# A change to a kernel

A Trainium2 kernel in raw Bass. Each change is traced through the code before it is run; then its result is given, and at the end why.

## The inputs

From the reference program:

~~~python
D_MODEL = 1024
BATCH = 1
SEQ = 128
DEPTH = 2
DEC_BATCH = 1
DEC_SEQ = 512
PAST_LEN = 128
GRID_W = 64
HEAD_DIM = 64
N_HEADS = 8
N_KV_HEADS = 2
ATTN_WIDTH = N_HEADS * HEAD_DIM
KV_WIDTH = N_KV_HEADS * HEAD_DIM
POOL_WIDTH = D_MODEL - ATTN_WIDTH
POOL_WINDOWS = (2, 4, 8, 16)
N_POOL_GROUPS = 4
POOL_GROUP_DIM = POOL_WIDTH // N_POOL_GROUPS
IN_WIDTH = ATTN_WIDTH + 2 * KV_WIDTH + POOL_WIDTH
D_FF = 2816
CONV_WIDTH = 3
Q_BLOCK = 128
ROPE_THETA = 10000.0
EPS = 1e-6
N_MOD = 6
kernel_name = 'hybrid_attn_pool_diffusion_trunk'
_drawn_inputs = setup_inputs
def setup_inputs(seed: int = 0) -> dict:
    key = jax.random.key(seed)
    ks = jax.random.split(key, 24)
    nrm = jax.random.normal
    f32 = jnp.float32
    d = D_MODEL
    return {
        'x_prompt': nrm(ks[0], (BATCH, SEQ, d), f32),
        'x_sample': nrm(ks[1], (DEC_BATCH, DEC_SEQ, d), f32),
        'cache_k': nrm(ks[2], (DEC_BATCH, DEPTH, PAST_LEN, N_KV_HEADS, HEAD_DIM), f32),
        'cache_v': nrm(ks[3], (DEC_BATCH, DEPTH, PAST_LEN, N_KV_HEADS, HEAD_DIM), f32),
        'c': nrm(ks[4], (DEC_BATCH, d), f32),
        'c_ctx': nrm(ks[5], (d,), f32),
        'w_mod': nrm(ks[6], (DEPTH, d, N_MOD * d), f32) * (0.5 * d ** -0.5),
        'b_mod': nrm(ks[7], (DEPTH, N_MOD * d), f32) * 0.01,
        'norm1_g': 1.0 + 0.05 * nrm(ks[8], (DEPTH, d), f32),
        'w_in': nrm(ks[9], (DEPTH, d, IN_WIDTH), f32) * d ** -0.5,
        'q_norm_g': 1.0 + 0.05 * nrm(ks[10], (DEPTH, HEAD_DIM), f32),
        'k_norm_g': 1.0 + 0.05 * nrm(ks[11], (DEPTH, HEAD_DIM), f32),
        'w_pool': nrm(ks[12], (DEPTH, N_POOL_GROUPS, POOL_GROUP_DIM, POOL_GROUP_DIM), f32) * POOL_GROUP_DIM ** -0.5,
        'pool_scale': 1.0 + 0.05 * nrm(ks[13], (DEPTH, POOL_WIDTH), f32),
        'w_out': nrm(ks[14], (DEPTH, d, d), f32) * d ** -0.5,
        'norm2_g': 1.0 + 0.05 * nrm(ks[15], (DEPTH, d), f32),
        'w_up': nrm(ks[16], (DEPTH, d, 2 * D_FF), f32) * d ** -0.5,
        'conv_w': nrm(ks[17], (DEPTH, CONV_WIDTH, 2 * D_FF), f32) * CONV_WIDTH ** -0.5,
        'conv_b': nrm(ks[18], (DEPTH, 2 * D_FF), f32) * 0.01,
        'w_down': nrm(ks[19], (DEPTH, D_FF, d), f32) * D_FF ** -0.5,
        'final_norm_g': 1.0 + 0.05 * nrm(ks[20], (d,), f32),
    }
def setup_inputs(seed=0):
    import zlib
    import numpy as np
    out = dict(_drawn_inputs(seed))
    spreads = {}
    factors = {'cache_k': 8.0,
     'cache_v': 6.665,
     'b_mod': 3.696,
     'q_norm_g': 8.0,
     'pool_scale': 3.926,
     'conv_b': 8.0}
    for name, (base, spread) in spreads.items():
        noise = np.random.default_rng([zlib.crc32(name.encode()), seed]).standard_normal(out[name].shape)
        drawn = base * np.exp(spread * noise) if base else spread * noise
        out[name] = __import__('jax').numpy.asarray(drawn.astype(out[name].dtype))
    for name, factor in factors.items():
        out[name] = (out[name] * factor).astype(out[name].dtype)
    return out
~~~

## The kernel

This version passes the check below. Parts that the changes do not touch are left out, as marked.

~~~python
from contextlib import ExitStack
import numpy as np
import concourse.bass as bass
from concourse import mybir
F32 = mybir.dt.float32
F32R = mybir.dt.float32r
ALU = mybir.AluOpType
ACT = mybir.ActivationFunctionType
AX_X = mybir.AxisListType.X
P = 128
HALF = P // 2
QUAD = 32
# ... lines 13 to 16 left out
PAD = max(WINDOWS) // 2
def ds(start, size):
    return bass.ds(start, size)
def shape_constants(n_prompt, n_sample, head_dim):
    ident = np.eye(P, dtype=np.float32)
# ... lines 22 to 38 left out
    return np.concatenate([
        ident, block, ones, np.cos(angle), (np.sin(angle) * sign),
        np.broadcast_to(edges.reshape(1, -1), (P, edges.size)), fold], axis=1).astype(np.float32)
def build(nc, x_prompt, x_sample, cache_k, cache_v, c, c_ctx, w_mod, b_mod, norm1_g, w_in,
          q_norm_g, k_norm_g, w_pool, pool_scale, w_out, norm2_g, w_up, conv_w, conv_b,
          w_down, final_norm_g, consts, y_prompt, y_sample, new_k, new_v):
    DEPTH, D, IN_WIDTH = w_in.shape
    TP, TS = x_prompt.shape[1], x_sample.shape[1]
    T = TP + TS
    HALF_T = T // 2
    PAST = cache_k.shape[2]
    HD = cache_k.shape[4]
    KV = cache_k.shape[3] * HD
    NPOOL = w_pool.shape[1]
    AW = D - NPOOL * P
    NH = AW // HD
    GRP = NH // cache_k.shape[3]
    FF = w_down.shape[1]
    NK = D // P
    NT = T // P
    NQ = AW // P
    NF = FF // P
    NG = 2
    FG = NF // NG
    N_MOD = 6
    SCALE = float(HD) ** -0.5
    assert TP == P and TS % P == 0 and KV == P and PAST == P and NF % NG == 0 and HALF_T % 2 == 0
    SEG = ((0, 0, TP), (1, TP, T))
# ... lines 67 to 74 stand in the diff
        return L * PER_LAYER
    def tile_out(L):
        return tile_in(L) + N_IN
    def tile_up(L, g):
        return tile_out(L) + N_OUT + g * PER_GROUP
    def tile_down(L, g):
        return tile_up(L, g) + 2 * FG
    THIRD = [t + 2 for L in range(DEPTH) for t in (tile_in(L), tile_up(L, 0))]
    BLOCKS = [1, 0] + list(range(2, NT))
    UNITS = [(b, h) for b in BLOCKS for h in range(NH)]
    NU = len(UNITS)
    with ExitStack() as ctx:
        def sb(name, shape, dt=F32, at=ctx):
            return at.enter_context(nc.sbuf_tensor(name, shape, dt))
        def sem(name):
            return ctx.enter_context(nc.semaphore(name))
# ... lines 91 to 99 left out
        ident, head_ones, ones = (cst[:, i * P:(i + 1) * P] for i in range(3))
        cos, sin = (cst[:, 3 * P + i * TS:3 * P + (i + 1) * TS] for i in range(2))
# ... lines 102 to 108 left out
        wp = sb("wp", [P, NPOOL, P])
        past = sb("past", [P, 2, P])
        val = sb("val", [P, NT, P])
        k_out = sb("k_out", [P, P])
        sq = sb("sq", [P, 2, T])
        ssum = sb("ssum", [P, T])
        v_feat = sb("v_feat", [P, T])
# ... lines 116 to 119 left out
        with ExitStack() as inputs:
            in_hi = sb("in_hi", [P, NK, T], F32R, at=inputs)
            in_lo = sb("in_lo", [P, NK, T], F32R, at=inputs)
# ... lines 123 to 130 left out
            with ExitStack() as own:
# ... lines 132 to 140 left out
                U_P, U_S = PAD, TP + 2 * PAD
# ... lines 142 to 154 left out
        pair = [ctx.enter_context(nc.psum_tensor(f"pair{i}", [P, 2 * 512], F32)) for i in range(4)]
        LIN0 = 512 - HALF_T
        lin = [pair[i][:, LIN0:LIN0 + T] for i in range(4)]
        MODP = 832
        V_BMOD, V_CONVB, V_N1, V_N2, V_PS, V_QG, V_KG = (0, 0), (0, 48), (0, 92), (0, 100), (0, 108), (0, 112), (0, 113)
        V_TAP = ((1, 0), (1, NF * 2), (2, 0))
        V_FIN = (2, 44)
        N_ROWS = (114, 88, 52)
        assert 2 * NF == 44 and NK == 8
        def v(L, place, i, n=1):
            return vec[:, L, place[0], ds(place[1] + i, n)]
# ... lines 166 to 172 left out
        s_lin, s_free = sem("lin_done"), sem("lin_free")
        s_gain, s_mfirst = sem("gain_ready"), sem("first_used")
        s_mraw = [sem(f"mod_loaded{i}") for i in range(2)]
        s_macc, s_mred, s_mod = sem("mod_accumulated"), sem("mod_reduced"), sem("mod_ready")
# ... lines 177 to 183 left out
        s_vf, s_vt, s_val, s_pkt, s_pk = sem("v_copied"), sem("v_transposed"), sem("values_ready"), sem("past_transposed"), sem("past_key_ready")
        s_kt, s_kout = sem("new_key_transposed"), sem("new_key_copied")
        s_past, s_wp = sem("past_loaded"), sem("w_pool_loaded")
        s_out = sem("outputs_written")
        s_upad, s_u, s_tree, s_tstep, s_pooled = sem("pads_cleared"), sem("u_ready"), sem("window_sums"), sem("tree_step"), sem("pooled")
        s_pm, s_phi, s_plo = sem("pool_mixed"), sem("pool_hi"), sem("pool_lo")
# ... lines 190 to 192 left out
        s_pt, s_pte, s_o, s_ohi, s_olo = sem("prob_transposed"), sem("prob_t_ready"), sem("head_done"), sem("o_hi"), sem("o_lo")
# ... lines 194 to 199 left out
        w_up_v = [w_up[L].rearrange("(k p) n -> p k n", p=P) for L in range(DEPTH)]
        w_down_v = [w_down[L].rearrange("(k p) n -> p k n", p=P) for L in range(DEPTH)]
        def unit(C, k):
            return (C - 2) * NK + k
        def mlp_chunks(L, g):
            first = L * N_MOD + 5 + 3 * g
# ... lines 206 to 211 stand in the diff
            return rq[:, sign, at:at + 1]
        def up_result(g, j, s):
            return lin[2 + s if g == 0 and isinstance(j, int) and j == 1 else s]
        def e_of(n):
            return E_TILE.index(n) if n in E_TILE else None
        def upd_out(L):
# ... lines 218 to 221 left out
        def _(sp):
# ... lines 223 to 226 left out
            def load_mod(C, k, s):
                if C is None:
# ... lines 229 to 237 left out
            def load_in(L, n):
                load_w(tile_in(L) + n, n % 2, w_in_v[L][:, :, IN_COLUMN[n]:IN_COLUMN[n] + P], NK)
            def load_out(L, m):
                load_w(tile_out(L) + m, m % 2, w_out_v[L][:, :, m * P:(m + 1) * P], NK)
            sp.dma_start(ident, consts[:, 0:P]).then_inc(s_const0, 16)
# ... lines 243 to 259 left out
            sp.dma_start(xin[:, 1:NT, :], x_sample[0].rearrange("(t p) d -> p t d", p=P)).then_inc(s_x, 16)
# ... lines 261 to 267 left out
            for L in range(DEPTH):
                if L > 0:
                    sp.wait_ge(s_o, L * NU)
                sp.dma_start(past[:, 0, :], cache_k[0, L].rearrange("t h d -> t (h d)")).then_inc(s_past, 16)
                sp.dma_start(past[:, 1, :], cache_v[0, L].rearrange("t h d -> t (h d)")).then_inc(s_past, 16)
                sp.dma_start(wp[:, :, :], w_pool[L].rearrange("g c d -> c g d")).then_inc(s_wp, 16)
# ... lines 274 to 305 left out
                for g in range(NG):
                    A, B, C = mlp_chunks(L, g)
# ... lines 308 to 338 left out
            for b in range(NT):
                sp.wait_ge(s_yn, b + 1)
                dst = y_prompt[0] if b == 0 else y_sample[0, (b - 1) * P:b * P, :]
                sp.dma_start(dst, yout[:, b, :]).then_inc(s_out, 16)
            sp.wait_ge(s_out, 16 * (NT + 2 * DEPTH))
        @block.gpsimd
        def _(pool):
# ... lines 346 to 363 left out
            for L in range(DEPTH):
                if L > 0:
                    pool.wait_ge(s_lin, tile_in(L))
# ... lines 367 to 376 left out
                for g in range(NPOOL):
                    pool.wait_ge(s_u, 2 * (L * NPOOL + g + 1))
                    src, lo, hi = u[:, g, :], 0, U_W
                    for r in range(g + 1):
# ... lines 381 to 383 left out
                        if r == 0 and L * NPOOL + g > 0:
                            pool.wait_ge(s_pooled, L * NPOOL + g)
# ... lines 386 to 392 left out
                    for s, (at, n) in enumerate(((U_P, TP), (U_S, TS))):
                        for e_, a0 in enumerate((at, at + n - PAD)):
                            pool.tensor_tensor(src[:, a0:a0 + PAD], src[:, a0:a0 + PAD], edge[:, g, s, e_, :],
                                               ALU.mult).then_inc(s_tree, 1)
                for e in range(NE):
                    E = L * NE + e
# ... lines 399 to 402 left out
                    pool.tensor_tensor(rope[:, 1, :], rope[:, 0, :], sin, ALU.mult).then_inc(s_rp, 1)
                    pool.tensor_tensor(tgt, tgt, cos, ALU.mult).then_inc(s_rp, 1)
# ... lines 405 to 409 left out
                for g in range(NG):
                    def gate(j, L=L, g=g):
# ... lines 412 to 414 left out
                        pool.tensor_tensor(silu_a[:, :], silu_a[:, :], conv[:, 1, :], ALU.mult).then_inc(s_act, 1)
# ... lines 416 to 418 left out
                        pool.tensor_tensor(act_lo[:, j, :], silu_a[:, :], act_hi[:, j, :].bitcast(F32),
                                           ALU.subtract).then_inc(s_alo, 1)
# ... lines 421 to 426 left out
        def _(act_e):
            def hi(n, s, nk):
# ... lines 429 to 431 left out
                act_e.activation(w_hi[:, s, 0:nk, :], w_raw[:, s, 0:nk, :], ACT.Copy).then_inc(s_whi, 1)
            def slot_loads(n, s):
                return n // 2 + 1 if isinstance(n, int) else (n - s) // 2 + 1
            def hi_third(n, nk, w):
                act_e.wait_ge(s_raw[0], 16 * slot_loads(n, 0))
                act_e.activation(w[:, 0:nk, :], w_raw[:, 0, 0:nk, :], ACT.Copy).then_inc(s_whi, 1)
            def hi_at(base, i, s, nk):
                act_e.wait_ge(s_raw[s], 16 * (i + (base // 2 + 1)))
                act_e.wait_ge(s_lin, 2 * i + (base + s - 1))
                act_e.activation(w_hi[:, s, 0:nk, :], w_raw[:, s, 0:nk, :], ACT.Copy).then_inc(s_whi, 1)
# ... lines 442 to 448 left out
            def std(i):
                act_e.wait_ge(s_stat, i + 1)
                act_e.activation(rtok[:, :], pair[3][:, 0:NT], ACT.Sqrt, bias=eps[:, 0:1], scale=1.0 / D).then_inc(s_sd, 1)
            def norm(i, L, which):
                std(i)
                act_e.wait_ge(s_mod, L * N_MOD + 3 * which + 1)
# ... lines 455 to 460 left out
            act_e.activation(cond[:, :, :].rearrange("p a b -> p (a b)"), pair[2][0:P, 0:2 * NK], ACT.Silu).then_inc(s_cond, 1)
# ... lines 462 to 466 left out
            for k in range(NK):
                act_e.wait_ge(s_xt, k + 1)
                act_e.activation(x[:, k, :], pair[2 + k % 2][:, 0:T], ACT.Copy).then_inc(s_xe, 1)
# ... lines 470 to 476 left out
            for L in range(DEPTH):
                norm(2 * L, L, 0)
                hi_third(tile_in(L) + 2, NK, w_third_in)
                def k_std():
                    act_e.wait_ge(s_qst, L * NE + 1)
                    act_e.activation(k_rstd[:, :], lin[3], ACT.Sqrt, bias=eps[:, 0:1], scale=1.0 / HD).then_inc(s_qsd, 1)
                def q_std():
                    act_e.wait_ge(s_qst, (L + 1) * NE)
                    act_e.activation(rq[:, 0, :], pair[3][:, 0:NQ * NT * 2], ACT.Sqrt, bias=eps[:, 1:2],
                                     scale=1.0 / (HD * SCALE ** 2)).then_inc(s_qsd, 1)
                def q_hi(e):
                    act_e.wait_ge(s_qk, L * NE + e + 1)
                    for i in range(2):
                        a = i * HALF
                        act_e.activation(q_st[a:a + HALF, 2 * (e - 1) + i, :], qk[a:a + HALF, e % 3, :],
                                         ACT.Copy).then_inc(s_qs_hi, 1)
                for n in range(N_IN):
                    N = tile_in(L) + n
                    act_e.wait_ge(s_lin, N + 1)
                    e = e_of(n)
                    if e is not None:
                        E = L * NE + e
# ... lines 499 to 502 left out
                        act_e.activation(sq[:, E % 2, :], lin[n % 2], ACT.Square).then_inc(s_qsq, 1)
                        if e == 3:
                            act_e.wait_ge(s_kn, L + 1)
                        elif e > 3:
                            act_e.wait_ge(s_qs, 2 * (L * NQ + e - 3))
                        if e == 0:
                            act_e.activation(qk[:, 0, :], lin[n % 2], ACT.Copy).then_inc(s_free, 1)
                        else:
                            act_e.activation(qk[:, e % 3, :], lin[n % 2], ACT.Copy, scale=v(L, V_QG, 0)).then_inc(s_free, 1)
                    elif n == IN_V:
# ... lines 513 to 530 stand in the diff
                            for a in (g * HALF, (1 - g) * HALF):
# ... lines 532 to 556 stand in the diff
                            act_e.wait_ge(s_pt, un - 2)
                        act_e.activation(prob[i % 3][:, 0:nkeys], lin[i % 2][:, 0:nkeys], ACT.Exp,
                                         bias=small[:, i % 3, 0:1], scale=rq_of(0, i),
                                         accum_out=small[:, i % 3, 1:2]).then_inc(s_exp, 1)
                    if 2 <= i < NU + 2:
                        j = i - 2
                        nkeys = P if UNITS[j][0] == 0 else T
                        act_e.wait_ge(s_pt, L * NU + j + 1)
# ... lines 565 to 570 stand in the diff
                        act_e.wait_ge(s_o, L * NU + (pos + 1) * NH)
                        act_e.activation(in_hi[:, 0:NQ, b * P:(b + 1) * P], o_bank(pos), ACT.Copy).then_inc(s_ohi, 1)
                up = tile_up(L, 0)
                out = tile_out(L)
                for m in range(N_OUT):
                    N = out + m
                    act_e.wait_ge(s_lin, N + 1)
# ... lines 578 to 580 left out
                act_e.preload_act_table(ACT.Silu)
                for g in range(NG):
                    def up_iter(j, nxt, nk, L=L, g=g):
                        n = (L * NG + g) * FG + j
                        base = tile_up(L, g)
                        for s in range(2):
# ... lines 587 to 592 left out
                            act_e.activation(conv[:, s, :], up_result(g, j, s), ACT.Identity, bias=v(L, V_CONVB, s * NF + g * FG + j),
                                             scale=v(L, V_TAP[1], s * NF + g * FG + j)).then_inc(s_ctr, 1)
# ... lines 595 to 612 left out
                    for m in range(NK):
# ... lines 614 to 617 left out
                        if g == NG - 1:
                            squares(2 * L + 2, upd_down(L, g) + m + 1, m)
                            if L == DEPTH - 1:
                                if m >= 2:
                                    act_e.wait_ge(s_yt, m - 1)
                                act_e.activation(yf[:, m % 2, :], x[:, m, :], ACT.Copy,
                                                 scale=v(0, V_FIN, m)).then_inc(s_y, 1)
            std(2 * DEPTH)
        @block.vector
        def _(dve):
            def y_copy(m):
                dve.wait_ge(s_yt, m + 1)
                dve.tensor_copy(yout[:, :, m * P:(m + 1) * P],
                                pair[2 + m % 2][:, 0:T].rearrange("p (t c) -> p t c", t=NT)).then_inc(s_ye, 1)
            def o_low(L, pos):
                b = BLOCKS[pos]
                dve.wait_ge(s_ohi, L * NT + pos + 1)
                dve.tensor_tensor(in_lo[:, 0:NQ, b * P:(b + 1) * P], o_bank(pos),
                                  in_hi[:, 0:NQ, b * P:(b + 1) * P].bitcast(F32), ALU.subtract).then_inc(s_olo, 1)
            def lo(n, s, nk):
                dve.wait_ge(s_whi, n + 1)
                if isinstance(n, int) and n in THIRD:
                    dve.wait_ge(s_lin, n - 1)
                    w = w_third_in if n % PER_LAYER == 2 else w_third
                    dve.tensor_tensor(w_lo[:, s, 0:nk, :], w_raw[:, s, 0:nk, :], w[:, 0:nk, :].bitcast(F32),
                                      ALU.subtract).then_inc(s_wlo, 1)
                    return
                dve.tensor_tensor(w_lo[:, s, 0:nk, :], w_raw[:, s, 0:nk, :], w_hi[:, s, 0:nk, :].bitcast(F32),
                                  ALU.subtract).then_inc(s_wlo, 1)
# ... lines 647 to 651 left out
            def mod_unit_at(C, k, s, half, first, conds=(0, 1)):
# ... lines 653 to 657 left out
                for ci in conds:
                    if first:
                        dve.tensor_scalar(mod_acc[:, ci, :], mod_raw[:, s, :], cond[:, ci, 0:1], None,
                                          ALU.mult).then_inc(s_macc, 1)
                    else:
                        dve.wait_ge(s_macc, 2 * k + (2 * unit(C, 0) + ci - 1))
                        dve.scalar_tensor_tensor(out=mod_acc[:, ci, :], in0=mod_raw[:, s, :],
                                                 scalar=cond[:, ci, ds(k, 1)], in1=mod_acc[:, ci, :],
                                                 op0=ALU.mult, op1=ALU.add).then_inc(s_macc, 1)
# ... lines 667 to 675 left out
            def mod_finish(C):
                if C is None:
                    return
                L, ch = C // N_MOD, C % N_MOD
                if C < 2:
                    dve.wait_ge(s_mfirst, NK)
                    for ci in range(2):
                        sums = pair[C][:, :].rearrange("p (j i r) -> p i j r", j=NK, i=2)[:, ci, :, 0]
                        ins = dve.tensor_tensor(mod[:, L, ch, ci, :], sums, v(L, V_BMOD, ch * NK, NK), ALU.add)
                else:
                    dve.wait_ge(s_mred, C - 1)
                    for r in range(P // QUAD):
                        rows_ = slice(r * QUAD, (r + 1) * QUAD)
                        sums = pair[2][rows_, MODP:MODP + 2 * D // QUAD].rearrange("p (i k r) -> p i k r", i=2, r=P // QUAD)
                        bias = vec[rows_, L, V_BMOD[0], V_BMOD[1] + ch * NK:V_BMOD[1] + (ch + 1) * NK]
                        ins = dve.tensor_tensor(mod[rows_, L, ch, :, :], sums[:, :, :, r],
                                                bias.rearrange("p (o k) -> p o k", o=1).to_broadcast([QUAD, 2, NK]), ALU.add)
                ins.then_inc(s_mod, 1)
                if ch % 3 == 1:
                    dve.wait_ge(s_mod, C + 1)
                    for ci in range(2):
                        ins = dve.scalar_tensor_tensor(out=gain[:, L, ch // 3, ci, :], in0=mod[:, L, ch, ci, :],
                                                       scalar=1.0, in1=v(L, (V_N1, V_N2)[ch // 3], 0, NK),
                                                       op0=ALU.add, op1=ALU.mult)
                    ins.then_inc(s_gain, 1)
            def norm(i, L, which):
# ... lines 702 to 705 left out
                for k in range(NK + 1):
                    if k < NK:
                        for ci, a, b in SEG:
                            if k >= 2:
                                dve.wait_ge(s_h, 2 * (i * NK + k - 2) + 1 + ci)
                            dve.scalar_tensor_tensor(out=norm_t[:, k % 2, a:b], in0=x[:, k, a:b],
                                                     scalar=gain[:, L, which, ci, k:k + 1], in1=lin[3][:, a:b],
                                                     op0=ALU.mult, op1=ALU.mult).then_inc(s_nt, 1)
                    if k > 0:
                        for ci, a, b in SEG:
                            dve.wait_ge(s_hhi, 2 * (i * NK + k - 1) + 1 + ci)
                            dve.scalar_tensor_tensor(out=in_lo[:, k - 1, a:b], in0=norm_t[:, (k - 1) % 2, a:b],
                                                     scalar=mod[:, L, 3 * which, ci, k - 1:k],
                                                     in1=in_hi[:, k - 1, a:b].bitcast(F32),
                                                     op0=ALU.add, op1=ALU.subtract).then_inc(s_h, 1)
# ... lines 721 to 732 left out
            for L in range(DEPTH):
                norm(2 * L, L, 0)
                def k_norm():
# ... lines 736 to 738 left out
                    dve.wait_ge(s_free, L * (N_IN - NPOOL) + 1)
                    for d, a, b in ((keys[:, 0:TP], 0, TP), (keys[:, TP + PAST:], TP, T)):
                        ins = dve.scalar_tensor_tensor(out=d, in0=qk[:, 0, a:b], scalar=v(L, V_KG, 0),
                                                       in1=k_rstd[:, a:b], op0=ALU.mult, op1=ALU.mult)
                    ins.then_inc(s_kn, 1)
                    dve.wait_ge(s_kn, L + 1)
                def q_recip():
                    dve.wait_ge(s_qsd, 2 * L + 2)
                    dve.reciprocal(rq[:, 0, :], rq[:, 0, :]).then_inc(s_qrs, 1)
                    dve.wait_ge(s_qrs, 2 * L + 2)
                    dve.tensor_scalar(rq[:, 1, :], rq[:, 0, :], -1.0, None, ALU.mult).then_inc(s_nrq, 1)
                def shuffle(e):
                    E = L * NE + e
                    if e > 0:
                        dve.wait_ge(s_free, L * (N_IN - NPOOL) + E_TILE[e] - IN_K + 1)
                    if E > 0:
                        dve.wait_ge(s_rp, 2 * E)
                    latent = keys[:, TP + PAST:] if e == 0 else qk[:, e % 3, TP:T]
                    dve.stream_shuffle(rope[:, 0, :], latent, [(i + 16) % 32 for i in range(32)]).then_inc(s_shuf, 1)
                def q_low(e):
                    for i in range(2):
                        a, o = i * HALF, (1 - i) * HALF
                        dve.wait_ge(s_qs_hi, 2 * (L * NQ + e - 1) + i + 1)
                        dve.tensor_tensor(q_st[o:o + HALF, 2 * (e - 1) + i, :], qk[a:a + HALF, e % 3, :],
                                          q_st[a:a + HALF, 2 * (e - 1) + i, :].bitcast(F32),
                                          ALU.subtract).then_inc(s_qs, 1)
                def window_end(g):
                    dve.wait_ge(s_tree, 4 * (L * NPOOL + g + 1))
                    for at, n in ((U_P, TP), (U_S, TS)):
                        ins = dve.scalar_tensor_tensor(out=u[:, g, at:at + n], in0=tree[:, g % 2, at:at + n],
# ... lines 769 to 779 stand in the diff
                    dve.wait_ge(s_lin, N + 1)
                    if n < NPOOL:
                        if n == 0:
                            dve.wait_ge(s_upad, 3 * (L + 1))
                        src = lin[2 if n == 2 else n % 2]
# ... lines 785 to 818 stand in the diff
                        nkeys = P if UNITS[i][0] == 0 else T
                        dve.wait_ge(s_s, un + 1)
                        dve.tensor_reduce(small[:, i % 3, 3:4], lin[i % 2][:, 0:nkeys], AX_X, ALU.max).then_inc(s_max, 1)
                        dve.wait_ge(s_max, un + 1)
                        if i >= 3:
                            dve.wait_ge(s_exp, un - 2)
                        if i == 0:
                            dve.wait_ge(s_nrq, L + 1)
                        dve.tensor_tensor(small[:, i % 3, 0:1], small[:, i % 3, 3:4], rq_of(1, i), ALU.mult)\
                           .then_inc(s_neg, 1)
                    if i > 0:
                        un, j = L * NU + i - 1, (i - 1) % 3
                        nkeys = P if UNITS[i - 1][0] == 0 else T
                        dve.wait_ge(s_exp, un + 1)
                        dve.reciprocal(small[:, j, 2:3], small[:, j, 1:2]).then_inc(s_rec, 1)
# ... lines 834 to 841 stand in the diff
                        k = i // 4 - 1
                        mod_unit(3, k, k % 2, (i % 4 // 2,))
                    if L == 0 and i == 4 + 4 * NK:
                        mod_part_sums(3)
                o_low(L, NT - 1)
                for m in range(N_OUT):
                    N = tile_out(L) + m
                    if m == 0:
                        dve.wait_ge(s_mod, L * N_MOD + 3)
                    residual(N, m % 2, L, 2, m)
                    lo(N + 2, m % 2, NK)
                    if L == 0 and m == 1:
                        mod_finish(3)
# ... lines 855 to 859 left out
                    if L == 0 and m == NK - 1:
                        mod_finish(4)
                norm(2 * L + 1, L, 1)
                for g in range(NG):
                    base = tile_up(L, g)
                    A, B, C = mlp_chunks(L, g)
                    def up_iter(j, nxt, nk, chunk=None, j0=0, L=L, g=g, base=base):
                        n = (L * NG + g) * FG + j
                        for s in range(2):
                            dve.wait_ge(s_ctr, 2 * n + s + 1)
                            tap = 4 * (2 * n + s)
                            for r, (t, sh) in enumerate(((0, -1), (2, 1))):
                                for ci, a, b in SEG:
# ... lines 873 to 875 left out
                                    ins = dve.scalar_tensor_tensor(
                                        out=conv[:, s, d0:d1], in0=up_result(g, j, s)[:, d0 + sh:d1 + sh],
                                        scalar=v(L, V_TAP[t], s * NF + g * FG + j), in1=conv[:, s, d0:d1],
                                        op0=ALU.mult, op1=ALU.add).then_inc(s_tap, 1)
# ... lines 880 to 899 left out
                    dve.wait_ge(s_mod, (L + 1) * N_MOD)
# ... lines 901 to 918 left out
            for b in range(NT):
                dve.tensor_scalar(yout[:, b, :], yout[:, b, :], rtok[:, b:b + 1], None, ALU.mult).then_inc(s_yn, 1)
        @block.tensor
        def _(pe):
# ... lines 923 to 930 left out
            def linear(n, s, nk, rhs_hi, rhs_lo, dst=None, wait_k=None, order=None):
                pe.wait_ge(s_wlo, n + 1)
                order = list(order or range(nk))
                for k in order:
                    if wait_k is not None:
                        wait_k(k)
                    ins = split_matmul(lin[s] if dst is None else dst, s, k, rhs_hi, rhs_lo, k, k == order[0], k == order[-1])
                ins.then_inc(s_lin, 1)
# ... lines 939 to 964 left out
            def stat(i, between=None):
                pe.wait_ge(s_ss, (i + 1) * (NK - 1))
                if i % 2 == 1:
                    pe.wait_ge(s_olo, (i // 2 + 1) * NT)
# ... lines 969 to 986 left out
            def mod_reduce(C):
                if C is None:
                    return
                pe.wait_ge(s_mpart, C - 1)
                pe.wait_ge(s_mod, C)
                pe.matmul(pair[2][:, MODP:MODP + 2 * D // QUAD], fold, mod_part[:, :, :].rearrange("p i b -> p (i b)"),
                          start=True, stop=True).then_inc(s_mred, 1)
            def keep_busy(n):
                for _ in range(n):
                    pe.matmul(pair[2][:, 0:P], ident, ones, start=True, stop=True)
# ... lines 997 to 1022 left out
            pe.transpose(pair[2][:, 0:2 * NK], cond_rows[:, :], ident[0:2 * NK, 0:2 * NK]).then_inc(s_vec_t, 1)
# ... lines 1024 to 1050 left out
            def q_stat(E):
                pe.wait_ge(s_qsq, E + 1)
                if E % NE == 0:
                    for hf in range(2):
                        a = hf * HALF_T
                        ins = pe.matmul(lin[3][:, a:a + HALF_T], head_ones, sq[:, E % 2, a:a + HALF_T], start=True, stop=True)
                else:
                    if E % NE == 1:
                        pe.wait_ge(s_qsd, 2 * (E // NE) + 1)
                    for b in range(NT):
                        c = ((E % NE - 1) * NT + b) * 2
                        ins = pe.matmul(pair[3][:, c:c + 2], sq[:, E % 2, b * P:(b + 1) * P], head_ones[:, 0:P:HD],
                                        start=True, stop=True)
                ins.then_inc(s_qst, 1)
            for L in range(DEPTH):
                if L == 0:
                    pe.wait_ge(s_mod, 2)
                else:
                    pe.wait_ge(s_xupd, upd_down(L - 1, NG - 1) + NK)
                linear_pair(tile_in(L), NK, in_hi, in_lo, *h_wait(2 * L))
                linear_third(tile_in(L) + 2, NK, in_hi, in_lo, lin[2], w_third_in)
                for n in range(3, N_IN):
                    if n - 2 < IN_K:
# ... lines 1074 to 1116 stand in the diff
                    pe.wait_ge(s_qs, 2 * L * NQ + h + 1)
                    runs = ((0, 0, 2 * P),) if b == 0 else tuple((TP + hf * HALF_T, hf * HALF_T, HALF_T) for hf in range(2))
                    for kc, oc, n in runs:
                        for r, kk in enumerate((k_hi, k_lo)):
                            ins = pe.matmul(lin[i % 2][:, oc:oc + n], q_st[:, h, b * P:(b + 1) * P],
                                            kk[:, h // GRP, kc:kc + n], start=r == 0, stop=r == 1)
                    ins.then_inc(s_s, 1)
                def transpose_prob(i):
                    un = L * NU + i
# ... lines 1126 to 1128 left out
                    else:
                        pe.wait_ge(s_val, L + 1)
                        pe.wait_ge(s_kout, L + 1)
                    for kt in range(1 if UNITS[i][0] == 0 else NT):
                        ins = pe.transpose(pair[2][:, kt * P:(kt + 1) * P], prob[i % 3][:, kt * P:(kt + 1) * P], ident)
                    ins.then_inc(s_pt, 1)
                def weigh_pair(i):
                    b, h = UNITS[i]
                    pos = i // NH
                    un = L * NU + i
                    g = h // GRP
                    pe.wait_ge(s_pte, un + 2)
                    if h == 0:
                        if pos >= 2:
# ... lines 1143 to 1148 stand in the diff
                        vv = val[:, 0, g * HD:(g + 1) * HD] if b == 0 else \
                            past[:, 1, g * HD:(g + 1) * HD] if kt == 0 else val[:, kt, g * HD:(g + 1) * HD]
                        for side in range(2):
                            ins = pe.matmul(pair[3][side * HALF:(side + 1) * HALF, c:c + P], vv,
                                            prob_place[(i + side) % 4][:, kt * P:(kt + 1) * P],
                                            start=kt == 0, stop=kt == nkt - 1)
                            if kt == nkt - 1:
# ... lines 1156 to 1161 stand in the diff
                    if i + 2 < NU:
# ... lines 1163 to 1168 stand in the diff
                    if k == 0:
                        pe.wait_ge(s_olo, (L + 1) * NT)
                for m in range(N_OUT):
                    if m == 2 and L == 0:
                        mod_reduce(3)
                    if m >= 2:
                        pe.wait_ge(s_xupd, upd_out(L) + m - 1)
                    linear(tile_out(L) + m, m % 2, NK, in_hi, in_lo, wait_k=out_wait if m == 0 else None,
                           order=list(range(NQ, NK)) + list(range(NQ)))
                norm_stat(2 * L + 1, 4 if L == 0 else None)
                for g in range(NG):
                    base = tile_up(L, g)
                    A, B, C = mlp_chunks(L, g)
                    def up_iter(j, L=L, g=g, base=base):
                        for s in range(2):
                            pe.wait_ge(s_tap, 8 * j + (8 * (L * NG + g) * FG - 4 + 4 * s))
                            linear(2 * j + (base + s), s, NK, in_hi, in_lo)
                    if g == 0:
                        pe.wait_ge(s_xupd, upd_out(L) + NK)
                        linear_pair(base, NK, in_hi, in_lo, *h_wait(2 * L + 1))
                        pe.wait_ge(s_mod, L * N_MOD + 5)
                        linear_third(base + 2, NK, in_hi, in_lo, lin[2], w_third)
                        linear(base + 3, 1, NK, in_hi, in_lo, lin[3])
                    else:
                        for s in range(2):
                            pe.wait_ge(s_xupd, upd_down(L, g - 1) + NK - 1 + s)
                            linear(base + s, s, NK, in_hi, in_lo)
# ... lines 1196 to 1249 left out
~~~

## The check

Each version is built for the chip and then run in the instruction-level simulator with its race detector on. The run must end, and the outputs must be finite and agree with the reference within bounds. A version can fail by a data race, a semaphore race, a deadlock, NaN or inf, wrong values, a read of memory that it has not written, or a refusal by the build. The simulator fills memory that was never written with NaN and refuses most reads of bytes that still belong to an earlier tile. The race detector takes semaphore waits and drains, with what follows from them, as order. Queue order serves between TensorE's matmuls and transposes, except in the row-tile case below; on another engine it does not order a compute instruction's write after an earlier compute instruction's read, whatever the distance. It also counts as data races, when nothing orders them, two engines on one PSUM bank and 32-partition quadrant, reads included; two matmuls from different row tiles of one tiling mode into one bank and quadrant; and two Pool instructions in which different Q7 cores both read or both write the same 16 partitions, the cores being counted from each operand's start partition. A wait on an engine's compute instruction covers its earlier compute instructions. Most reads of SBUF or PSUM bytes last written under another tensor's name are refused, padding included.

## Change 1, to the kernel above

~~~diff
--- before.py
+++ after.py
@@ -67,8 +67,8 @@
     N_IN, N_OUT = IN_WIDTH // P, NK
     PER_GROUP = 2 * FG + NK
     PER_LAYER = N_IN + N_OUT + NG * PER_GROUP
-    IN_U, IN_K, IN_V, IN_Q = 0, NPOOL, NPOOL + 1, NPOOL + 2
-    IN_COLUMN = [AW + 2 * KV + P * g for g in range(NPOOL)] + [AW, AW + KV] + [P * t for t in range(NQ)]
+    IN_U, IN_K, IN_Q, IN_V = 0, NPOOL, NPOOL + 1, NPOOL + 1 + NQ
+    IN_COLUMN = [AW + 2 * KV + P * g for g in range(NPOOL)] + [AW] + [P * t for t in range(NQ)] + [AW + KV]
     NE = 1 + NQ
     E_TILE = [IN_K] + [IN_Q + t for t in range(NQ)]
     def tile_in(L):
@@ -206,6 +206,8 @@
             return [C if C < DEPTH * N_MOD else None for C in range(first, first + 3)]
         def o_bank(pos):
             return pair[3][:, (pos % 2) * 512:(pos % 2) * 512 + NQ * P].rearrange("p (t c) -> p t c", t=NQ)
+        NMIX = NPOOL + 1
+        mix = pair[3][:, 512:1024]
         def rq_of(sign, i):
             b, h = UNITS[i]
             at = (h // 2 * NT + b) * 2 + h % 2
@@ -513,18 +515,12 @@
                         act_e.activation(v_feat[:, :], lin[n % 2], ACT.Copy).then_inc(s_free, 1)
                     if N + 2 not in THIRD:
                         hi(N + 2, n % 2, NK)
-                    if n == IN_K + 1:
+                    if n == IN_K:
                         k_std()
                     if n == IN_Q + 1:
-                        act_e.wait_ge(s_vt, L + 1)
-                        if L > 0:
-                            act_e.wait_ge(s_out, 16 * 2 * L)
-                            act_e.wait_ge(s_o, L * NU)
-                        act_e.activation(val[:, :, :], pair[2][:, 0:T].rearrange("p (t c) -> p t c", t=NT),
-                                         ACT.Copy).then_inc(s_val, 1)
+                        act_e.wait_ge(s_pkt, L + 1)
                         act_e.activation(keys[:, TP:TP + PAST], pair[2][:, T:T + P], ACT.Copy).then_inc(s_pk, 1)
-                        act_e.wait_ge(s_val, L + 1)
-                        act_e.dma_start(new_v[0, L].rearrange("t h d -> t (h d)"), val[:, 0, :]).then_inc(s_out, 16)
+                    if n == IN_Q + 2:
                         act_e.wait_ge(s_qk, L * NE + 1)
                         act_e.wait_ge(s_pk, L + 1)
                         for g in range(KV // HD):
@@ -532,25 +528,40 @@
                                 act_e.activation(k_hi[a:a + HALF, g, :], keys[g * HALF:(g + 1) * HALF, :],
                                                  ACT.Copy).then_inc(s_ks_hi, 1)
                     if n == IN_Q + 2:
-                        act_e.wait_ge(s_kt, L + 1)
-                        act_e.activation(k_out[:, :], pair[2][:, T:T + P], ACT.Copy).then_inc(s_kout, 1)
-                        act_e.wait_ge(s_kout, L + 1)
-                        act_e.dma_start(new_k[0, L].rearrange("t h d -> t (h d)"), k_out[:, :]).then_inc(s_out, 16)
                         q_hi(1)
                     if n == IN_Q + 3:
+                        act_e.wait_ge(s_kt, L + 1)
+                        if L > 0:
+                            act_e.wait_ge(s_out, 16 * 2 * L)
+                        act_e.activation(k_out[:, :], pair[2][:, T:T + P], ACT.Copy).then_inc(s_kout, 1)
                         q_hi(2)
-                for g in range(NPOOL):
-                    act_e.wait_ge(s_pm, L * NPOOL + g + 1)
-                    act_e.activation(in_hi[:, NQ + g, :], lin[g % 2], ACT.Copy,
-                                     scale=v(L, V_PS, g)).then_inc(s_phi, 1)
-                    if g == 1:
                         q_std()
-                q_hi(3)
+                        act_e.preload_act_table(ACT.Exp)
+                def mix_hi(j):
+                    act_e.wait_ge(s_pm, L * NMIX + j + 1)
+                    if j < NPOOL:
+                        act_e.activation(in_hi[:, NQ + j, TP:T], mix, ACT.Copy, scale=v(L, V_PS, j)).then_inc(s_phi, 1)
+                        return
+                    for g in range(NPOOL):
+                        ins = act_e.activation(in_hi[:, NQ + g, 0:TP], mix[:, g * P:(g + 1) * P], ACT.Copy, scale=v(L, V_PS, g))
+                    ins.then_inc(s_phi, 1)
+                def values():
+                    act_e.wait_ge(s_vt, L + 1)
+                    if L > 0:
+                        act_e.wait_ge(s_out, 16 * 2 * L)
+                        act_e.wait_ge(s_o, L * NU)
+                    act_e.activation(val[:, :, :], pair[2][:, 0:T].rearrange("p (t c) -> p t c", t=NT),
+                                     ACT.Copy).then_inc(s_val, 1)
+                def new_cache_out():
+                    act_e.wait_ge(s_val, L + 1)
+                    act_e.dma_start(new_v[0, L].rearrange("t h d -> t (h d)"), val[:, 0, :]).then_inc(s_out, 16)
+                    act_e.wait_ge(s_kout, L + 1)
+                    act_e.dma_start(new_k[0, L].rearrange("t h d -> t (h d)"), k_out[:, :]).then_inc(s_out, 16)
                 for i in range(NU + 4):
                     if i < NU:
                         un = L * NU + i
                         nkeys = P if UNITS[i][0] == 0 else T
-                        if i == 2:
+                        if i == 3:
                             q_hi(NQ)
                         act_e.wait_ge(s_neg, un + 1)
                         if i >= 3:
@@ -565,6 +576,13 @@
                         if j >= 4:
                             act_e.wait_ge(s_o, L * NU + j - 3)
                         act_e.activation(prob_place[j % 4][:, 0:nkeys], pair[2][:, 0:nkeys], ACT.Copy).then_inc(s_pte, 1)
+                    if i == 0:
+                        q_hi(3)
+                        values()
+                    if i % 2 == 0 and i // 2 < NMIX:
+                        mix_hi(i // 2)
+                    if i == 2 * NMIX:
+                        new_cache_out()
                     if i >= 4 and (i - 3) % NH == 0:
                         pos = (i - 3) // NH - 1
                         b = BLOCKS[pos]
@@ -769,11 +787,18 @@
                                                        scalar=1.0 / WINDOWS[g], in1=u[:, g, at:at + n],
                                                        op0=ALU.mult, op1=ALU.subtract)
                     ins.then_inc(s_pooled, 1)
-                def pool_low(g):
-                    dve.wait_ge(s_phi, L * NPOOL + g + 1)
-                    dve.scalar_tensor_tensor(out=in_lo[:, NQ + g, :], in0=lin[g % 2], scalar=v(L, V_PS, g),
-                                             in1=in_hi[:, NQ + g, :].bitcast(F32), op0=ALU.mult,
-                                             op1=ALU.subtract).then_inc(s_plo, 1)
+                def mix_low(j):
+                    dve.wait_ge(s_phi, L * NMIX + j + 1)
+                    if j < NPOOL:
+                        dve.scalar_tensor_tensor(out=in_lo[:, NQ + j, TP:T], in0=mix, scalar=v(L, V_PS, j),
+                                                 in1=in_hi[:, NQ + j, TP:T].bitcast(F32), op0=ALU.mult,
+                                                 op1=ALU.subtract).then_inc(s_plo, 1)
+                        return
+                    for g in range(NPOOL):
+                        ins = dve.scalar_tensor_tensor(out=in_lo[:, NQ + g, 0:TP], in0=mix[:, g * P:(g + 1) * P],
+                                                       scalar=v(L, V_PS, g), in1=in_hi[:, NQ + g, 0:TP].bitcast(F32),
+                                                       op0=ALU.mult, op1=ALU.subtract)
+                    ins.then_inc(s_plo, 1)
                 units_at = {0: (0, 1), 1: (2, 3), 2: (4,), 3: (5,), 4: (6,), 5: (7,)} if L == 0 else {}
                 for n in range(N_IN):
                     N = tile_in(L) + n
@@ -785,34 +810,31 @@
                         dve.tensor_copy(u[:, n, U_P:U_P + TP], src[:, 0:TP]).then_inc(s_u, 1)
                         dve.tensor_copy(u[:, n, U_S:U_S + TS], src[:, TP:T]).then_inc(s_u, 1)
                     lo(N + 2, n % 2, NK)
-                    if e_of(n - 1) is not None:
+                    if e_of(n - 1) is not None and n < IN_V:
                         if e_of(n - 1) == 0:
                             k_norm()
                         shuffle(e_of(n - 1))
                     if 2 <= n < 2 + NPOOL:
                         window_end(n - 2)
-                    if n == IN_Q + 1:
+                    if n == IN_Q + 2:
                         for g in range(KV // HD):
                             for i, a in enumerate((g * HALF, (1 - g) * HALF)):
                                 dve.wait_ge(s_ks_hi, (L * 2 + g) * 2 + 1)
                                 own = slice(g * HALF, (g + 1) * HALF)
                                 dve.tensor_tensor(k_lo[a:a + HALF, g, :], keys[own, :], k_hi[own, g, :].bitcast(F32),
                                                   ALU.subtract).then_inc(s_ks, 1)
-                    if n in (IN_Q + 2, IN_Q + 3):
-                        q_low(n - IN_Q - 1)
+                    if n == IN_Q + 2:
+                        q_low(1)
+                    if n == IN_Q + 3:
+                        q_low(2)
+                        shuffle(NQ)
+                        q_recip()
+                        if L == 0:
+                            mod_finish(2)
                     for k in units_at.get(n, ()):
                         mod_unit(2, k, k % 2)
                     if L == 0 and n == 5:
                         mod_part_sums(2)
-                for g in range(NPOOL):
-                    pool_low(g)
-                    if g == 0:
-                        shuffle(NQ)
-                    if g == 1:
-                        q_recip()
-                q_low(3)
-                if L == 0:
-                    mod_finish(2)
                 for i in range(NU + 1):
                     if i < NU:
                         un = L * NU + i
@@ -834,8 +856,12 @@
                         dve.wait_ge(s_rec, un + 1)
                         dve.tensor_scalar(prob[j][:, 0:nkeys], prob[j][:, 0:nkeys],
                                           small[:, j, 2:3], None, ALU.mult).then_inc(s_prob, 1)
-                    if i == 2:
+                    if i == 1:
+                        q_low(3)
+                    if i == 3:
                         q_low(NQ)
+                    if i % 2 == 1 and i // 2 < NMIX:
+                        mix_low(i // 2)
                     if 5 <= i and (i - 4) % NH == 0:
                         o_low(L, (i - 4) // NH - 1)
                     if L == 0 and i % 2 == 0 and 4 <= i < 4 + 4 * NK:
@@ -1074,43 +1100,45 @@
                         pe.wait_ge(s_u, 2 * (L * NPOOL + n - 1))
                     else:
                         pe.wait_ge(s_free, L * (N_IN - NPOOL) + n - 1 - IN_K)
-                    linear(tile_in(L) + n, n % 2, NK, in_hi, in_lo)
-                    if n > 0 and e_of(n - 1) is not None:
-                        q_stat(L * NE + e_of(n - 1))
+                    def stat_between(k, n=n):
+                        if k == NK // 2 and e_of(n - 1) is not None:
+                            q_stat(L * NE + e_of(n - 1))
+                        if k == NK - 1 and n == IN_V and L == 0:
+                            pe.wait_ge(s_kout, L + 1)
+                            mod_reduce(2)
+                    linear(tile_in(L) + n, n % 2, NK, in_hi, in_lo, wait_k=stat_between)
                     if n == IN_Q:
-                        pe.wait_ge(s_free, L * (N_IN - NPOOL) + IN_V - IN_K + 1)
                         pe.wait_ge(s_past, 32 * (L + 1))
-                        for b in range(NT):
-                            pe.transpose(pair[2][:, b * P:(b + 1) * P], v_feat[:, b * P:(b + 1) * P], ident)
-                        pe.transpose(pair[2][:, T:T + P], past[:, 0, :], ident).then_inc(s_vt, 1)
+                        pe.transpose(pair[2][:, T:T + P], past[:, 0, :], ident).then_inc(s_pkt, 1)
                     if n == IN_Q + 2:
                         pe.wait_ge(s_pk, L + 1)
                         pe.wait_ge(s_kn, L + 1)
                         pe.transpose(pair[2][:, T:T + P], keys[:, 0:P], ident).then_inc(s_kt, 1)
-                pe.wait_ge(s_wp, 16 * (L + 1))
-                pe.wait_ge(s_val, L + 1)
-                keep_busy(15)
-                for g in range(NPOOL):
-                    pe.wait_ge(s_pooled, L * NPOOL + g + 1)
-                    if g < 2:
-                        pe.wait_ge(s_free, L * (N_IN - NPOOL) + N_IN - 1 + g - IN_K)
+                def mix_product(j):
+                    if j == 0:
+                        pe.wait_ge(s_wp, 16 * (L + 1))
+                        pe.wait_ge(s_pooled, (L + 1) * NPOOL)
                     else:
-                        pe.wait_ge(s_plo, L * NPOOL + g - 1)
-                    d = lin[g % 2]
-                    pe.matmul(d[:, 0:TP], wp[:, g, :], u[:, g, U_P:U_P + TP], start=True, stop=True)
-                    cut = HALF_T - TP
-                    pe.matmul(d[:, TP:HALF_T], wp[:, g, :], u[:, g, U_S:U_S + cut], start=True, stop=True)
-                    pe.matmul(d[:, HALF_T:T], wp[:, g, :], u[:, g, U_S + cut:U_S + TS], start=True,
-                              stop=True).then_inc(s_pm, 1)
-                    if g == 1:
-                        q_stat(L * NE + NQ)
-                if L == 0:
-                    mod_reduce(2)
+                        pe.wait_ge(s_plo, L * NMIX + j)
+                    if j < NPOOL:
+                        pe.matmul(mix, wp[:, j, :], u[:, j, U_S:U_S + TS], start=True, stop=True).then_inc(s_pm, 1)
+                        return
+                    for g in range(NPOOL):
+                        ins = pe.matmul(mix[:, g * P:(g + 1) * P], wp[:, g, :], u[:, g, U_P:U_P + TP], start=True, stop=True)
+                    ins.then_inc(s_pm, 1)
+                def transpose_values():
+                    pe.wait_ge(s_free, L * (N_IN - NPOOL) + IN_V - IN_K + 1)
+                    pe.wait_ge(s_kout, L + 1)
+                    if L == 0:
+                        pe.wait_ge(s_mod, 3)
+                    for b in range(NT):
+                        ins = pe.transpose(pair[2][:, b * P:(b + 1) * P], v_feat[:, b * P:(b + 1) * P], ident)
+                    ins.then_inc(s_vt, 1)
                 def scores(i):
                     b, h = UNITS[i]
                     un = L * NU + i
                     if i < 2:
-                        pe.wait_ge(s_plo, L * NPOOL + NPOOL - 1 + i)
+                        pe.wait_ge(s_free, L * (N_IN - NPOOL) + N_IN - 1 + i - IN_K)
                         pe.wait_ge(s_ks, 4 * (L + 1))
                     else:
                         pe.wait_ge(s_exp, un - 1)
@@ -1143,6 +1171,8 @@
                             pe.wait_ge(s_olo, L * NT + pos - 1)
                         if pos == 0:
                             pe.wait_ge(s_qsd, 2 * (L + 1))
+                        if pos == 1:
+                            pe.wait_ge(s_plo, (L + 1) * NMIX)
                     c = (pos % 2) * 512 + h // 2 * P
                     nkt = 1 if b == 0 else NT
                     for kt in range(nkt):
@@ -1156,6 +1186,8 @@
                                 ins.then_inc(s_o, 1)
                 scores(0)
                 scores(1)
+                transpose_values()
+                mix_product(0)
                 for i in range(NU + 3):
                     if i >= 4 and i % 2 == 0:
                         weigh_pair(i - 4)
@@ -1163,6 +1195,8 @@
                         scores(i + 2)
                     if 1 <= i <= NU:
                         transpose_prob(i - 1)
+                    if i % 2 == 1 and (i + 1) // 2 < NMIX:
+                        mix_product((i + 1) // 2)
                 for i in range(2):
                     pe.wait_ge(s_exp, (L + 1) * NU - 1 + i)
                 def out_wait(k):
~~~

### Trace

1. The hunks in order:
- IN_Q moves to 5..8 and IN_V to 9, with `IN_COLUMN` permuted to match.
- `NMIX` = 5; `mix` = pair[3] columns 512:1024 (bank 1).
- ACT: `k_std` moves to n=4, the past key waits `s_pkt`, and k_hi moves to n=7. k_out, q_hi(2), q_std and an Exp preload go to n=8. New are `mix_hi`, `values` and `new_cache_out`.
- ACT attention loop: q_hi(3) and values at i=0, q_hi(4) at i=3, mix_hi at i=0,2,4,6,8, cache DMAs at i=10.
- DVE: `mix_low`, k_lo at n=7, and q_low, shuffle(4), q_recip and mod_finish(2) at n=8. In its loop, q_low(3) at i=1, q_low(4) at i=3, mix_low at i=1,3,5,7,9.
- PE: `q_stat` sits inside `linear`, mod_reduce(2) inside linear 9, `mix_product` and `transpose_values` follow scores(0) and scores(1), and there is a new `s_plo` wait at pos 1.

2. Constants: T=640, NK=8, N_IN=10, NQ=4, NE=5, N_IN-NPOOL=6. Columns are u at 768 + 128g, K at 512, Q at 0..384, V at 640. Ten tiles match ten columns. E_TILE = 4,5,6,7,8. lin is 192:832 of each pair.

3. Does `s_free` still count properly? Tiles 4..9 each increment once. For n=6 PE waits 1 (tile 4 used lin[0]); for n=9 it waits 4 (tile 7 used lin[1]). `scores(0)` waits 6L+5, tile 8 in lin[0]; `scores(1)` waits 6L+6, V in lin[1]. The Square reads precede the incrementing copies on ACT, so the waits cover them. Each count names the right occupant.

4. Can q_stat inside a linear block or damage its sum? At n=5, k=4 it waits `s_qsq` 1, from ACT n=4, which precedes `k_std`. `k_std` then waits `s_qst` 1. There is no circle. q_stat(1), in linear 6, waits `s_qsd` 1 before touching pair[3] bank 0. The linear accumulates in pair[0] or pair[1], other banks, so the Trainium skill's PSUM rule that a first matmul clears bits only in its own bank leaves it whole. For n=5..9 the e values are 0..4, and `s_qst` reaches 5.

5. pair[2] 640:768, the past key: at n=5 PE writes it. Its earlier tenant lin[2] (tile 2) was read by DVE; PE at n=4 waited `s_u` 6 and at n=5 waits 8. ACT at n=6 waits `s_pkt` and reads, incrementing `s_pk`. PE at n=7 waits `s_pk` and `s_kn` and transposes the new key. The removed `s_o` wait protected keys too: at L=1 ACT has passed `s_lin` of layer 1, which follows the PE scores that waited `s_ks`, so the old key readers are done.

6. Middle of the projection. ACT n=7 waits `s_kn`, then `s_qk` 1; Pool's rope follows shuffle(0) at DVE n=5. It writes k_hi, then q_hi(1) waits `s_qk` 2, fed by shuffle(1) at DVE n=6. DVE n=7 issues shuffle(2), k_lo and q_low(1). For g=1, k_lo waits `s_ks_hi` 3, and the first ACT write of that g is the `own` half it reads. ACT n=8 overwrites qk slot 1 only after `s_qs` 2, q_low(1).

7. Is there a circle at n=8? ACT: k_out after `s_kt` (PE n=7); q_hi(2) after `s_qk` 3; q_std after `s_qst` 5, given in linear 9 at k=4. PE at k=7 waits `s_kout` 1, already behind, then `s_mpart` 1 (DVE n=5) and `s_mod` 2. DVE n=8 waits q_hi(2), `s_free` 5, `s_rp` 8, `s_qsd` 2, and then `s_mred` 1 from PE. Linear 9 needs `s_wlo` 10, from DVE n=7. Nothing in linear 9 needs DVE to be past n=8, so this opens.

8. `transpose_values` writes pair[2] 0:640, both banks. ACT reads k_out in bank 1: `s_kout` is waited. DVE mod_finish(2) reads 832:896 in bank 1: `s_mod` 3 is waited at L=0. The values are then read by ACT, and the first prob transpose waits `s_val`. The bank is never shared unordered.

9. First trips of attention. ACT i=0 performs exp(0), q_hi(3), values (needs `s_vt`) and mix_hi(0) (needs `s_pm` 1). PE supplies both before its loop; scores(0) and scores(1) need only q_low(1). PE i=0: scores(2) waits `s_exp` 1 and `s_qs` 3, q_low(2) from n=8. DVE i=1 gives neg(1), waits exp(0), then q_low(3) and mix_low(0) with `s_phi` 1. PE i=1 does scores(3) and transpose_prob(0), then waits `s_plo` 1. ACT i=2 waits `s_pt` 1, issued before that product, then `s_pm` 2. All advance.

10. Does q_low(4) hold up ACT? ACT i=3 runs q_hi(4) before waiting `s_neg`, and DVE i=3 issues neg(3) before q_low(4). scores(4) at PE i=2 needs `s_qs` 5, from DVE i=1; scores(6) at PE i=4 needs 7, from DVE i=3. PE i=3 waits `s_plo` 2 from mix_low(1) at DVE i=3, whose `s_phi` 2 came at ACT i=2. No cycle.

11. Last mix trips: mix_product(4) at PE i=7 waits `s_plo` 4 from DVE i=7. ACT reads at i=8, DVE at i=9. Layer 1 uses bases of 5 in `s_pm`, `s_phi` and `s_plo` alike.

12. Bank 1 of pair[3]: before mix_product(0) the last reader is k_std, ordered by `s_qsd`; q_std reads only columns 0:40 in bank 0. Weigh pairs of pos 0 write bank 0. weigh_pair(8), at PE i=12, waits `s_plo` 5(L+1), and only then enters bank 1. That wait also covers the output projection's read of in_hi and in_lo 4..7. Those slots were inputs of linears 0..9; `s_pm` follows the last of these on PE, so overwriting is ordered.

13. Operands: a 512-column fp32 output fills exactly one bank. Sample slices are TP:T = 512 wide, prompt slices four times 128, so every in_hi and in_lo column is written. DVE takes one PSUM input. u and wp are now read during attention: the wp reload waits `s_o` 40 and u is rewritten after layer 1's `s_lin`, both later. Whether u shares space with prob is in left-out allocation lines; nothing printed shows it.

14. Cache outputs: the DMAs at i=10 wait `s_val` and `s_kout`. In layer 1 both overwrites wait `s_out` 32, exactly the two DMAs of layer 0. The final total is 16·(5+4), unchanged.

15. No fault emerges. The riskiest new access is mix in the bank of odd output blocks, closed by `pe.wait_ge(s_plo, (L + 1) * NMIX)`; next is the values transpose beside mod_finish, closed by `pe.wait_ge(s_mod, 3)`. What stays uncertain is the left-out allocations and waits. The forecast is a pass.

Verdict before the run: it passes the check (chance of passing: 84 in 100).

### Result

The version passed the check. It also gave the right result on a Trainium2 chip.

## Why change 1 passed

A near version deadlocked:

~~~text
DeadlockException: Deadlock detected!
simulate(): machine quiescent with 8 timeline(s) still parked — deadlock:
  Core 0: PE waits for ACT, ACT waits for PE.
  The program has branches, so an instruction said to be still to come may never run.
  Core 0: PE is stuck at I-6586 (EventSemaphore, just before kernel.py:1018): new_key_copied (Sem150) is 0 and must be >= 1. ACT I-1339 (Activation, kernel.py:536) would add 1, but comes 5 instructions after I-1331, where ACT is stuck; 1 more instruction would add to it.
[cut]
~~~

From that version to this one:

~~~diff
--- before.py
+++ after.py
@@ -1104,4 +1104,7 @@
                         if k == NK // 2 and e_of(n - 1) is not None:
                             q_stat(L * NE + e_of(n - 1))
+                        if k == NK - 1 and n == IN_V and L == 0:
+                            pe.wait_ge(s_kout, L + 1)
+                            mod_reduce(2)
                     linear(tile_in(L) + n, n % 2, NK, in_hi, in_lo, wait_k=stat_between)
                     if n == IN_Q:
@@ -1112,7 +1115,4 @@
                         pe.wait_ge(s_kn, L + 1)
                         pe.transpose(pair[2][:, T:T + P], keys[:, 0:P], ident).then_inc(s_kt, 1)
-                        if L == 0:
-                            pe.wait_ge(s_kout, L + 1)
-                            mod_reduce(2)
                 def mix_product(j):
                     if j == 0:
~~~

The fragile place is the shared upper bank of `pair[2]`. ACT copies the new key from columns 640:768 into `k_out`, while `mod_reduce(2)` writes columns 832:896 of that bank. The check counts TensorE and ACT in one bank and quadrant as a race, and the Trainium skill's PSUM page calls it a collision. So `pe.wait_ge(s_kout, L + 1)` must precede the product, and its place decides liveness.

The near version put the wait at n=7, right after the key transpose and before linear 8. ACT issues the `k_out` copy under `if n == IN_Q + 3:`, in trip n=8. That trip opens with `act_e.wait_ge(s_lin, N + 1)`, a count only linear 8 supplies. The message names PE waiting for `new_key_copied` at 0 and ACT stuck five instructions before I-1339. ACT's wait is likely this `s_lin` one, since the message does not name it.

Here `if k == NK - 1 and n == IN_V and L == 0:` puts the wait inside linear 9. Linear 8 is already issued and ACT's trip n=8 can run. Besides linear 8, the printed waits up to the copy need `s_kt` from n=7 and `s_qs` 2 from DVE n=7, nothing issued inside linear 9. `q_stat(4)`, which ACT needs later in that trip for `q_std`, is issued inside linear 9 at k=4, before the wait. DVE's `mod_finish(2)` at n=8 gets its product from k=7 of linear 9, and the latest count that linear 9 needs from DVE is `s_wlo` 10, given at n=7.

The trace in hindsight. The forecast was right. Step 7 decided it: it found `s_kout`, `s_mpart` and `s_mod` obtainable inside linear 9. It did not spell out that ACT's n=8 trip needs `s_lin` from linear 8, the dependency that sank the near version. Step 8 named the bank sharing for the values transpose, but no step said why `mod_reduce(2)` must wait for `s_kout`.

Two phrases are false. Step 1 says that k_hi "moves to n=7", but `IN_Q` was 6 before the change, so its old place under `if n == IN_Q + 1:` was already n=7; likewise k_out was already at n=8. Step 9: "scores(0) and scores(1) need only q_low(1)". They also wait `s_free` 5 and 6, as step 3 had stated, and `s_ks` 4. The conclusions stand.

Steps 13 and 15 left open whether hidden allocations or waits could break the longer life of `u` and `wp`; the pass in the simulator and the right result on the chip leave no sign of it.

To carry over. When a wait for another engine's copy is moved within an in-order instruction stream, check which loop trip of that engine issues the copy, and that every product this trip waits for up to the copy is issued before the wait.
